# A change to a kernel

A Trainium2 kernel in Tile. Each change is traced through the code before it is run; then its result is given, and at the end why.

## The inputs

From the reference program:

~~~python
D_MODEL = 1024
BATCH = 1
SEQ = 512
DEPTH = 1
MIX_WIDTH = D_MODEL
HEAD_DIM = 64
ATTN_WIDTH = MIX_WIDTH // 2
N_Q_HEADS = ATTN_WIDTH // HEAD_DIM
N_KV_HEADS = 2
KV_GROUP = N_Q_HEADS // N_KV_HEADS
KV_WIDTH = N_KV_HEADS * HEAD_DIM
WINDOW = 128
ATTN_BLOCK = 128
LRU_WIDTH = MIX_WIDTH - ATTN_WIDTH
LRU_BLOCKS = 8
LRU_BLOCK_W = LRU_WIDTH // LRU_BLOCKS
CONV_WIDTH = 4
LRU_C = 8.0
IN_SPLITS = [ATTN_WIDTH, ATTN_WIDTH + KV_WIDTH, ATTN_WIDTH + 2 * KV_WIDTH, ATTN_WIDTH + 2 * KV_WIDTH + LRU_WIDTH]
IN_COLS = ATTN_WIDTH + 2 * KV_WIDTH + 2 * LRU_WIDTH
N_EXPERTS = 32
TOP_K = 4
D_EXPERT = D_MODEL
SWIGLU_LIMIT = 7.0
SWIGLU_ALPHA = 1.702
MOE_BLOCK = 256
EPS = 1e-6
kernel_name = "hymba_griffin_swa_sink_moe_adaln"
_drawn_inputs = setup_inputs
def setup_inputs(seed: int = 0) -> dict:
    key = jax.random.key(seed)
    ks = jax.random.split(key, 26)
    L, D, E, F = DEPTH, D_MODEL, N_EXPERTS, D_EXPERT
    nrm = lambda k, shape, s: jax.random.normal(k, shape, jnp.float32) * s
    a0 = jax.random.uniform(ks[13], (L, LRU_WIDTH), jnp.float32, minval=0.9, maxval=0.999)
    root = a0 ** (1.0 / LRU_C)
    return {
        "x": nrm(ks[0], (BATCH, SEQ, D), 1.0),
        "c": nrm(ks[1], (BATCH, D), 1.0),
        "w_ada": nrm(ks[2], (L, D, 6 * D), 0.5 * D ** -0.5),
        "b_ada": nrm(ks[3], (L, 6 * D), 0.02),
        "g_mix": 1.0 + nrm(ks[4], (L, D), 0.05),
        "w_in": nrm(ks[5], (L, D, IN_COLS), D ** -0.5),
        "conv_w": nrm(ks[6], (L, CONV_WIDTH, LRU_WIDTH), CONV_WIDTH ** -0.5),
        "conv_b": nrm(ks[7], (L, LRU_WIDTH), 0.02),
        "w_rg_a": nrm(ks[8], (L, LRU_BLOCKS, LRU_BLOCK_W, LRU_BLOCK_W), LRU_BLOCK_W ** -0.5),
        "b_rg_a": nrm(ks[9], (L, LRU_BLOCKS, LRU_BLOCK_W), 0.02),
        "w_rg_x": nrm(ks[10], (L, LRU_BLOCKS, LRU_BLOCK_W, LRU_BLOCK_W), LRU_BLOCK_W ** -0.5),
        "b_rg_x": nrm(ks[11], (L, LRU_BLOCKS, LRU_BLOCK_W), 0.02),
        "lru_lambda": jnp.log(root) - jnp.log1p(-root),
        "sinks": nrm(ks[12], (L, N_Q_HEADS), 0.5),
        "g_attn_out": 1.0 + nrm(ks[14], (L, ATTN_WIDTH), 0.05),
        "g_lru_out": 1.0 + nrm(ks[15], (L, LRU_WIDTH), 0.05),
        "w_out": nrm(ks[16], (L, MIX_WIDTH, D), MIX_WIDTH ** -0.5),
        "g_ffn": 1.0 + nrm(ks[17], (L, D), 0.05),
        "w_router": nrm(ks[18], (L, D, E), D ** -0.5),
        "b_router": nrm(ks[19], (L, E), 0.01),
        "w_gu": nrm(ks[20], (L, E, D, 2 * F), D ** -0.5),
        "b_gu": nrm(ks[21], (L, E, 2 * F), 0.02),
        "w_down": nrm(ks[22], (L, E, F, D), F ** -0.5),
        "b_down": nrm(ks[23], (L, E, D), 0.02),
        "g_final": 1.0 + nrm(ks[24], (D,), 0.05),
    }
def setup_inputs(seed=0):
    import zlib
    import numpy as np
    out = dict(_drawn_inputs(seed))
    spreads = {}
    factors = {'b_rg_a': 33.232,
     'b_rg_x': 7.266,
     'sinks': 8.0,
     'b_router': 3.459,
     'b_gu': 8.0,
     'b_down': 8.0}
    for name, (base, spread) in spreads.items():
        noise = np.random.default_rng([zlib.crc32(name.encode()), seed]).standard_normal(out[name].shape)
        drawn = base * np.exp(spread * noise) if base else spread * noise
        out[name] = __import__('jax').numpy.asarray(drawn.astype(out[name].dtype))
    for name, factor in factors.items():
        out[name] = (out[name] * factor).astype(out[name].dtype)
    return out
~~~

## The kernel

This version passes the check below. Parts that the changes do not touch are left out, as marked.

~~~python
from contextlib import ExitStack
import concourse.bass as bass
import concourse.tile as tile
from concourse import mybir
from concourse._compat import with_exitstack
FT = mybir.dt.float32
BF = mybir.dt.bfloat16
FR = mybir.dt.float32r
I32 = mybir.dt.int32
U32 = mybir.dt.uint32
AF = mybir.ActivationFunctionType
OP = mybir.AluOpType
# ... lines 13 to 16 left out
S = 512
D = 1024
NT = 4
KD = 8
HD = 64
NE = 32
# ... lines 23 to 25 left out
NSLOT = 21
DEPTH = 4
EARLY = 6
# ... lines 29 to 32 left out
def block_kernel(ctx, tc, x, c, w_ada, b_ada, g_mix, w_in, conv_w, conv_b, w_rg_a, b_rg_a, w_rg_x,
# ... lines 34 to 36 left out
    V, A, PE, G = nc.vector, nc.scalar, nc.tensor, nc.gpsimd
    MS = bass.MemoryType
    keep = ctx.enter_context(tc.tile_pool(name="keep", bufs=1))
    wk = ctx.enter_context(tc.tile_pool(name="work", bufs=1))
    ring = ctx.enter_context(tc.tile_pool(name="ring", bufs=1))
    dram = ctx.enter_context(tc.tile_pool(name="dram", bufs=1, space=MS.DRAM))
    h2_d = dram.tile([S, D], FT, name="h2_d")
    x1_d = dram.tile([S * 4, 256], FT, name="x1_d")
    mod_d = dram.tile([2, 2 * D], FT, name="mod_d")
    ctx.enter_context(tc.manual_schedule())
    psp = ctx.enter_context(tc.tile_pool(name="psum", bufs=1, space=MS.PSUM))
    pall = psp.tile([128, 8, 512], FT, name="pall")
    turn = {"b": 0, "t": 0, "s": 0}
    def bank():
        turn["b"] = (turn["b"] + 1) % 6
        return pall[:, turn["b"], :]
    def tr():
        turn["t"] ^= 1
        return pall[:, 6 + turn["t"], :]
    def slot(i, name="wc"):
        return ring.tile([128, 2048], FT, name=name, tag=f"r{i}")
    class Carve:
        def __init__(self, i):
            self.t, self.o = slot(i, f"small{i}"), 0
        def tile(self, shape, dt, name=None, **kw):
            n = 1
            for d in shape[1:]:
                n *= d
            w = n if dt != BF else n // 2
            v = self.t[:shape[0], self.o:self.o + w]
            self.o += (w + 7) // 8 * 8
            assert self.o <= 2048, name
            v = v if dt == FT else v.bitcast(dt)
            if len(shape) == 3:
                v = v.rearrange("p (a b) -> p a b", a=shape[1])
            if len(shape) == 4:
                v = v.rearrange("p (a b c) -> p a b c", a=shape[1], b=shape[2])
            return v
    pa, pb, pc, pm = [Carve(i) for i in (17, 18, 19, 20)]
    a4 = [wk.tile([128, D], FT, name=f"a{i}") for i in range(NA4)]
    a4 += [pc.tile([128, D], FT) for i in range(NA4, 7)]
    xg = wk.tile([128, D], FT, name="xg")
    gt1 = wk.tile([128, KD, 128], FT, name="gt1", tag="xT", bufs=1).rearrange("p k n -> p (k n)")
    kT0 = wk.tile([128, 512], FT, name="kT", tag="bg", bufs=1)
    vv = pb.tile([128, 512], FT, name="vv").rearrange("p (t n) -> p t n", t=NT)
    def s2():
        turn["s"] ^= 1
        i = turn["s"]
        return a4[4 + i // 2][:, (i % 2) * 512:(i % 2) * 512 + 512]
# ... lines 86 to 89 left out
    for r0, ap in ((R_C, r128(c)), (R_GMIX, r128(g_mix)), (R_SH, r128(b_ada)[:16])):
        A.dma_start(rows[r0:r0 + ap.shape[0]], ap)
    xs = a4[:4]
    for tb in range(NT):
        nc.sync.dma_start(xs[tb], x[0, tb * 128:(tb + 1) * 128, :])
    def load_ada(g, k, i):
        w = slot(i)
        nc.sync.dma_start(w, w_ada[0, k * 128:(k + 1) * 128, g * 2048:(g + 1) * 2048])
        return w
    def load_cols(i, s):
        w = slot(s).rearrange("p (k n) -> p k n", k=KD)
        nc.sync.dma_start(w, w_in[0, :, i * 256:(i + 1) * 256].rearrange("(k p) n -> p k n", p=128))
        return w
    def load_first(j):
        ws = []
        for h in range(2):
            w = slot(2 + 2 * j + h).rearrange("p (k n) -> p k n", k=KD)
# ... lines 107 to 117 left out
    jp = pb.tile([128, 128], I32, name="jp")
    G.iota(jp, pattern=[[1, 128]], base=0, channel_multiplier=-1)
# ... lines 120 to 122 left out
    G.memset(xg[:, 512:], 0.0)
# ... lines 124 to 126 left out
    wr = pb.tile([128, KD, NE], FT, name="wr")
    brb = pm.tile([128, NE], FT, name="brb")
    btg = keep.tile([128, 768], FT, name="btg")
    def rep_rows(dst, src, off, dims, n=32):
        G.dma_start(dst, bass.AP(tensor=src.tensor, offset=src.offset + off, ap=[[0, n]] + dims))
    for r0, ap in (
# ... lines 133 to 136 left out
        G.dma_start(rows2[r0 - 32:r0 - 32 + ap.shape[0]], ap)
# ... lines 138 to 142 left out
    for nm, src in (("a", w_rg_a), ("x", w_rg_x)):
        G.dma_start(wg[nm], src[0].rearrange("(b two) i j -> (two i) b j", two=2))
# ... lines 145 to 149 left out
    A.activation(xg[:, 0:32], ones, AF.Sqrt)
    cols = pm.tile([128, R_END], FT, name="cols")
    def turn_rows(src, r0, n):
        pt = tr()
        PE.transpose(pt[:, :n], src, ident[:n, :n])
# ... lines 155 to 161 left out
    def rstd_of(dst, ssq, n, w, E=V):
        v = wk.tile([128, w], FT, name="rv", tag=f"rv{w}", bufs=2)
        q = wk.tile([128, w], FT, name="rq", tag=f"rq{w}", bufs=2)
        V.tensor_scalar(v, ssq, 1.0 / n, EPS, op0=OP.mult, op1=OP.add)
        A.activation(q, v, AF.Sqrt)
# ... lines 167 to 170 left out
        E.tensor_mul(dst, q, v)
    ssq = pm.tile([128, NT, 2], FT, name="ssq")
    rs1 = pm.tile([128, NT], FT, name="rs1")
    hts = [slot(i, "hT").rearrange("p (k n) -> p k n", k=4) for i in range(2)]
# ... lines 175 to 177 left out
    def split(h, l, v, E=V):
        A.activation(h, v, AF.Copy)
        E.tensor_tensor(l, v, h, op=OP.subtract)
    def parts(i, sh, sl):
        hi[i], lo[i] = [slot(s, "wp").rearrange("p (k n) -> p k n", k=KD).bitcast(FR) for s in (sh, sl)]
# ... lines 183 to 186 left out
    def split_part(i, k0, k1, E=V):
        split(hi[i][:, k0:k1, :], lo[i][:, k0:k1, :], wi[i][:, k0:k1, :], E)
# ... lines 189 to 194 left out
    def hcol(k, sl=slice(0, S)):
        return hhs[k // 4][:, k % 4, sl], hls[k // 4][:, k % 4, sl]
    mrow0 = [xg[:, i * 256:i * 256 + 256] for i in range(2)]
    mcol0 = pb.tile([128, 2, 2], FT)
    pconv = [pall[:, i, :] for i in range(4)]
    sh1c = pm.tile([128, KD], FT, name="sh1c")
    g1c = pm.tile([128, KD], FT, name="g1c")
# ... lines 202 to 205 left out
    def ada12(g, k0, k1):
        p = tr()
        for k in range(k0, k1):
            for j in range(4):
                PE.matmul(p[32 * j:32 * j + 32], cols[:, R_C + k:R_C + k + 1].to_broadcast([128, 32]),
                          sent[g, k][:, j * 512:j * 512 + 512], start=(k == k0), stop=(k == k1 - 1),
                          tile_position=(0, 32 * j))
        V.tensor_add(mrow[:, g - 1, :], p, mrow[:, g - 1, :])
    def ada0(j):
        p = pall[:, 6 + j % 2, 0:256]
        for k in range(KD):
            for h in range(2):
                g = 2 * h + k % 2
                PE.matmul(p[32 * g:32 * g + 32], cols[:, R_C + k:R_C + k + 1].to_broadcast([128, 32]),
                          wa0[j][h][:, k, :], start=(k < 2), stop=(k >= KD - 2), tile_position=(0, 32 * g))
        A.activation(mrow0[j % 2], p, AF.Copy)
    def scaled(j):
        m = mrow0[j % 2]
        p = pall[:, 6 + j % 2, 256:].rearrange("p (i n) -> p i n", i=2)
# ... lines 225 to 229 left out
        ks = slice(2 * j, 2 * j + 2)
        V.tensor_tensor(sh1c[:, ks], p[:, 0:2], cols[:, R_SH + 2 * j:R_SH + 2 * j + 2], op=OP.add)
        V.tensor_tensor(g1c[:, ks], p[:, 2:4], cols[:, R_SC + 2 * j:R_SC + 2 * j + 2], op=OP.add)
        V.tensor_mul(g1c[:, ks], g1c[:, ks], cols[:, R_GMIX + 2 * j:R_GMIX + 2 * j + 2])
        for k in (2 * j, 2 * j + 1):
            h = hhs[k // 4][:, k % 4, :]
            A.activation(h, hT(k), AF.Identity, scale=g1c[:, k:k + 1], bias=sh1c[:, k:k + 1])
            V.tensor_scalar(hT(k), hT(k), g1c[:, k:k + 1], sh1c[:, k:k + 1], op0=OP.mult, op1=OP.add)
            V.tensor_tensor(hls[k // 4][:, k % 4, :], hT(k), h, op=OP.subtract)
    def recurrent(j, bs):
        for b in bs:
            for k in (2 * j, 2 * j + 1):
                mm3(pconv[b], *wcol(3 + b // 2, k, b % 2 * 128), *hcol(k), k == 0, k == KD - 1)
    pk = pall[:, 4, :]
    pv = pall[:, 5, :]
    def keys_values(j):
        for k in (2 * j, 2 * j + 1):
            mm3(pk, *wcol(2, k, 0), *hcol(k), k == 0, k == KD - 1)
            mm3(pv, *wcol(2, k, 128), *hcol(k), k == 0, k == KD - 1)
    def log_decay():
        V.tensor_scalar(t0, lam, -1.0, None, op0=OP.mult)
        V.tensor_tensor(t0, t0, lam, op=OP.min)
        A.activation(t0, t0, AF.Exp)
# ... lines 253 to 265 left out
    def transposed(dst, src, second=None, nxt=tr):
        for q in range(2):
            p = nxt().rearrange("p (k n) -> p k n", k=4)
            for i in range(4):
                k = 4 * q + i
                PE.transpose(p[:, i, :], src[:, k * 128:(k + 1) * 128], ident)
            if q and second:
                second.tensor_copy(dst(q), p)
            else:
                A.activation(dst(q), p, AF.Copy)
    def halves(q, sh, sl):
        hhs[q], hls[q] = [slot(s, "hp").rearrange("p (k n) -> p k n", k=4).bitcast(FR) for s in (sh, sl)]
    xn = a4[4:7] + [gt1]
    for t0_, t1_ in ((0, 1), (1, 2), (2, 4)):
        for tb in range(t0_, t1_):
            A.activation(xn[tb], xs[tb], AF.Square, accum_out=ssq[:, tb, 0:1])
# ... lines 282 to 284 left out
    for tb in range(NT):
        ts = slice(tb * 128, tb * 128 + 128)
        transposed(lambda q: hts[q][:, :, ts], xn[tb], V, lambda q=[]: q.append(0) or pall[:, (2 * tb + len(q) + 5) % 8, :])
# ... lines 288 to 325 left out
    ident4 = pm.tile([128, NE], FT, name="ident4")
    V.tensor_reduce(ident4, ident.rearrange("p (g e) -> p e g", g=4), axis=AX.X, op=OP.add)
    iota_e = pm.tile([128, NE], FT, name="iota_e")
    G.iota(iota_e, pattern=[[1, NE]], base=0, channel_multiplier=0, allow_small_or_imprecise_dtypes=True)
    tri = pm.tile([128, 128], BF, name="tri")
    V.tensor_scalar(tri, jp, 0, None, op0=OP.is_gt)
    oneb = pm.tile([128, 128], BF, name="oneb")
    V.memset(oneb, 1.0)
    posm = keep.tile([128, NT, NE], FT, name="posm")
    vals = keep.tile([128, NT, NE, 5], BF, name="vals")
    cnt = keep.tile([1, NE], I32, name="cnt")
    slots = keep.tile([128, 256], BF, name="slots")
    G.iota(slots, pattern=[[1, 256]], base=1, channel_multiplier=0,
           allow_small_or_imprecise_dtypes=True)
    rep = keep.tile([128, 128], BF, name="rep")
    repi = a4[4][:, :512].rearrange("p (t n) -> p t n", t=4)
    tmask = keep.tile([128, 4], FT, name="tmask")
    G.iota(repi, pattern=[[32, 4], [0, 4], [1, 32]], base=0, channel_multiplier=-1,
           allow_small_or_imprecise_dtypes=True)
    V.tensor_scalar(repi, repi, 0.0, None, op0=OP.is_equal)
    V.tensor_reduce(tmask, repi[:, :, :32], axis=AX.X, op=OP.add)
    reps = a4[4][:, 512:640]
# ... lines 348 to 353 left out
    G.iota(pcol, pattern=[[0, 1]], base=0, channel_multiplier=4, allow_small_or_imprecise_dtypes=True)
    V.tensor_copy(vals[:, :, :, 0], pcol[:, :, None].to_broadcast([128, NT, NE]))
# ... lines 356 to 374 left out
    G.dma_start(brb, bcast_rows(b_router, NE))
    for j in range(4):
        G.dma_start(btg[32 * j:32 * j + 32, :512].rearrange("e (two n) -> e two n", two=2),
                    b_gu[0].rearrange("e (two j n) -> e two j n", two=2, j=4)[:, :, j, :])
        G.dma_start(btg[32 * j:32 * j + 32, 512:], b_down[0, :, j * 256:(j + 1) * 256])
    for k in range(4, KD):
        send(1, k)
    def proj(col, p=None):
        p = bank() if p is None else p
        for k in range(KD):
            mm3(p, *wcol(col // 256, k, col % 256), *hcol(k), k == 0, k == KD - 1)
        return p
    def t8(i, name):
        return slot(i, name).rearrange("p (b n) -> p b n", b=4)
    xc, va, vi = t8(14, "xc"), t8(6, "va"), t8(7, "vi")
    def conv(b):
# ... lines 391 to 393 left out
        for j in range(3):
            V.scalar_tensor_tensor(xc[:, b, 3 - j:], p[:, :S - 3 + j], cw(j), xc[:, b, 3 - j:],
                                   op0=OP.mult, op1=OP.add)
    def gates(b):
# ... lines 398 to 404 left out
        A.activation(va[:, b, :], pr, AF.Sigmoid, bias=cols[:, R_BA + b:R_BA + b + 1])
        A.activation(vi[:, b, :], pi, AF.Sigmoid, bias=cols[:, R_BX + b:R_BX + b + 1])
# ... lines 407 to 409 left out
    for i in range(4):
        A.activation(kT[i // 2][i % 2 * HD:i % 2 * HD + HD], pk[i // 2 * HD:i // 2 * HD + HD], AF.Copy)
    vT = a4[5][:, :512]
    A.activation(vT, pv, AF.Copy)
# ... lines 414 to 423 left out
    def qproj(m):
        p = proj(m * 128)
        A.activation(qT[:, m, :], p, AF.Copy)
# ... lines 427 to 430 left out
    A.activation(vv, pt, AF.Copy)
# ... lines 432 to 440 left out
    for k in range(6, KD):
        send(2, k)
    for b in range(4):
        A.activation(hl[:, b, :], va[:, b, :], AF.Tanh, scale=ncoef[:, b:b + 1])
        V.tensor_scalar(hl[:, b, :], hl[:, b, :], 0.0, None, op0=OP.max)
    for b in range(4):
        A.activation(hl[:, b, :], hl[:, b, :], AF.Sqrt)
        V.tensor_mul(vi[:, b, :], vi[:, b, :], hl[:, b, :])
    def lru(b):
        A.activation(va[:, b, :], va[:, b, :], AF.Exp, scale=coef[:, b:b + 1])
# ... lines 451 to 458 left out
    g2c, sh2c = [keep.tile([128, KD], FT, name=n) for n in ("g2c", "sh2c")]
    gt2 = keep.tile([128, 256], FT, name="gt2")
    wr2 = pm.tile([128, KD, NE], FT, name="wr2")
# ... lines 462 to 466 left out
    def scores(qb):
        tsl = slice(qb * 128, (qb + 1) * 128)
        k0 = max(qb - 1, 0)
        nk = qb - k0 + 1
        off = 2 - nk
        sc = slot((1, 8)[qb % 2], "sc").rearrange("p (h a n) -> p h a n", h=8, a=2)
        pq = [pall[:, i, :].rearrange("p (i a n) -> p i a n", i=2, a=2) for i in range(4)]
        for g in range(4):
            if g % 2 == 0:
                yield
            for i in range(2):
                sl = slice(i * HD, (i + 1) * HD)
                PE.matmul(pq[g // 2 * 2 + i][:, g % 2, off:, :], qT[sl, g, tsl], kT[g // 2][sl, k0 * 128:(qb + 1) * 128],
# ... lines 480 to 482 left out
        for g in range(4):
            V.scalar_tensor_tensor(sc.rearrange("p (c g i) a n -> p c i g a n", c=2, g=2)[:, g // 2, g % 2, :, off:, :],
                                   pq[g][:, :, off:, :], HD ** -0.5,
                                   rel[:, None, off:, :].to_broadcast([128, 2, nk, 128]),
# ... lines 487 to 493 left out
    def softmax(qb):
        sc, st, off = SC[qb]
        for h in range(8):
            A.activation(sc[:, h, off:, :], sc[:, h, off:, :], AF.Exp, bias=st[:, 0, h:h + 1],
                         accum_out=st[:, 2, h:h + 1])
        A.activation(st[:, 1, :], st[:, 1, :], AF.Exp)
    def probs(qb):
# ... lines 501 to 503 left out
        V.tensor_tensor(sc[:, 0:4, off:, :], sc[:, 0:4, off:, :],
                        st[:, 3, 0:4, None, None].to_broadcast([128, 4, 2 - off, 128]), op=OP.mult)
        for h in range(4, 8):
            G.tensor_scalar(sc[:, h, off:, :], sc[:, h, off:, :], st[:, 3, h:h + 1], 0.0, op0=OP.mult, op1=OP.add)
    def values(qb, fill):
        sc, st, off = SC[qb]
        po_ = pall[:, 5, :]
        pts = {}
        steps = [(c_, a) for c_ in range(2) for a in range(off, 2)]
        for n in range(len(steps) + 1):
            if n < len(steps):
# ... lines 515 to 519 left out
                A.activation(pts[n], pp, AF.Copy)
# ... lines 521 to 528 left out
    def merge(qb, at):
        tsl = slice(qb * 128, (qb + 1) * 128)
        V.tensor_tensor(attnT[:, :, tsl], at, cols[:, R_GA:R_GA + 4, None].to_broadcast([128, 4, 128]),
                        op=OP.mult)
        sq = a4[5][:, 512:].rearrange("p (h n) -> p h n", h=4)
        A.activation(sq, at, AF.Square)
    def merged(qb, E=G):
        tsl = slice(qb * 128, (qb + 1) * 128)
        sq = a4[5][:, 512:].rearrange("p (h n) -> p h n", h=4)
# ... lines 538 to 540 left out
    lsq = a4[6][:, 512:]
    asq = xg[:, 0:512]
    def gelu(b):
# ... lines 544 to 546 left out
        A.activation(t, t, AF.Tanh)
# ... lines 548 to 564 left out
    def router_weights():
        yield
        V.tensor_tensor(wr2, wr, g2c[:, :, None].to_broadcast([128, KD, NE]), op=OP.mult)
        p = tr()
        for k in range(KD):
            if k == 4:
                yield
            PE.matmul(p[:, :NE], sh2c[:, k:k + 1].to_broadcast([128, 128]), wr[:, k, :],
                      start=(k == 0), stop=(k == KD - 1))
        V.tensor_add(brb, p[:, :NE], brb)
        yield
    woh, wol = {}, {}
    def parts_out(i, sh, sl):
        woh[i], wol[i] = [slot(s, "wop").rearrange("p (k n) -> p k n", k=2).bitcast(FR) for s in (sh, sl)]
# ... lines 579 to 584 left out
    def load_out(*which):
        for i in which:
            w = slot((9, 11, 12, 11)[i]).rearrange("p (k n) -> p k n", k=2)
# ... lines 588 to 594 left out
    def gate(m):
        p = pall[:, 4, :]
        for k in range(KD):
            mm3(p, *wcol(5 + m // 2, k, m % 2 * 128), *hcol(k), k == 0, k == KD - 1)
            if k in (1, 3):
                yield
        A.activation(gx, p, AF.Copy)
        A.activation(gts[m % 2], p, AF.Square)
# ... lines 603 to 617 left out
    gx = xg[:, 512:]
    gts = (a4[6][:, :512], a4[5][:, :512])
    def run_all(g):
        for _ in g:
            pass
# ... lines 623 to 627 left out
    run_all(scores(0))
# ... lines 629 to 631 left out
    run_all(scores(1))
# ... lines 633 to 637 left out
    run_all(gate(0))
    def after(qb, at):
        g = gelu(qb)
        softmax(qb + 1)
        next(g)
        merge(qb, at)
        if qb == 1:
            scale_out(1)
        probs(qb + 1)
        run_all(g)
        merged(qb)
    s = skip(scores(2))
    at = values(0, s)
    V.tensor_copy(sh2c, mod_cols(pb, "m2", 1)[1])
    V.tensor_copy(g2c, mod_cols(pb, "m3", 2)[0])
    after(0, at)
    run_all(s)
    run_all(gate(1))
    scale_out(0, G)
    s = skip(scores(3))
    at = values(1, s)
    after(1, at)
    run_all(s)
    parts_out(0, 15, 13)
    split_out(0, 0)
    run_all(gate(2))
# ... lines 664 to 672 left out
    at = values(2, gate_split())
# ... lines 674 to 676 left out
    after(2, at)
    run_all(router_weights())
    load_out(3)
    run_all(g3)
    run_all(gelu(3))
# ... lines 682 to 697 left out
    at = values(3, wout_1())
# ... lines 699 to 703 left out
    for i, sq in enumerate((asq, lsq)):
# ... lines 705 to 711 left out
    lg = pm.tile([128, NT, NE], FT, name="lg")
    tv = pm.tile([128, NT, 8], FT, name="tv")
    tix = pm.tile([128, NT, 8], U32, name="tix")
    sel4 = pm.tile([128, NT, TOPK, NE], FT, name="sel4")
    selb = pm.tile([128, NT, NE], BF, name="selb")
    x1 = xs
    ts_ = slot(8, "ts").rearrange("p (i n) -> p i n", i=4)
    ts_ = [ts_[:, i, :] for i in range(4)]
    turn["t4"] = 0
    h2T = slot(1, "h2T").rearrange("p (b k n) -> p b k n", b=2, k=KD)
    def assemble(tb, i):
        xt = x1[tb]
        for n in range(2):
            nsl = slice(n * 512, (n + 1) * 512)
            V.scalar_tensor_tensor(xt[:, nsl], po[tb, i, n], rsh[:, i, tb:tb + 1], xt[:, nsl],
                                   op0=OP.mult, op1=OP.add)
            if i:
                A.activation(ts_[turn["t4"]], xt[:, nsl], AF.Square, accum_out=ssq[:, tb, n:n + 1])
                turn["t4"] = (turn["t4"] + 1) % 3
    def normed(tb, E=V):
        V.tensor_add(ssq[:, tb, 0:1], ssq[:, tb, 0:1], ssq[:, tb, 1:2])
        rstd_of(rs1[:, tb:tb + 1], ssq[:, tb, 0:1], D, 1, E)
    def scaled_rows(tb):
        h2 = a4[4 + tb % 3]
        A.activation(h2, x1[tb], AF.Copy, scale=rs1[:, tb:tb + 1])
        return h2
    def store(tb):
        G.dma_start(h2_d[tb * 128:(tb + 1) * 128, :], scaled_rows(tb))
    def store_last():
        nc.sync.dma_start(h2_d[384:512, :], h2_last)
        for tb in (2, 3):
            store_x(tb, nc.sync)
    def store_x(tb, E):
        E.dma_start(x1_d.rearrange("(t j) n -> t (j n)", j=4)[tb * 128:(tb + 1) * 128, :], x1[tb])
    def turned(tb):
        xT = h2T[:, tb % 2]
        transposed(lambda q: xT[:, 4 * q:4 * q + 4, :], x1[tb])
    def router(tb):
        xT = h2T[:, tb % 2]
        p = bank() if tb + 1 < NT else pall[:, 3, :]
        for k in range(KD):
            g = k % 4
            PE.matmul(p[32 * g:32 * g + 32, :128], wr2[:, k, :], xT[:, k, :], start=(k < 4), stop=(k >= 4),
                      tile_position=(0, 32 * g))
        lt = ts_[3][:, tb * 128:tb * 128 + 128]
        A.activation(lt, p[:, :128], AF.Copy)
        lgp[tb] = (p[:, 128:128 + NE], lt)
    def summed(tb):
        p, lt = lgp[tb]
        PE.matmul(p, lt, ident4, start=True, stop=True)
        lgp[tb] = p
    lgp = {}
    def choose(tb):
        V.scalar_tensor_tensor(lg[:, tb, :], lgp[tb], rs1[:, tb:tb + 1], brb, op0=OP.mult, op1=OP.add)
        V.max(tv[:, tb, :], lg[:, tb, :])
        V.max_index(tix[:, tb, :], tv[:, tb, :], lg[:, tb, :])
        V.tensor_tensor(sel4[:, tb], iota_e[:, None, :].to_broadcast([128, TOPK, NE]),
                        tix[:, tb, :TOPK, None].to_broadcast([128, TOPK, NE]), op=OP.is_equal)
        V.tensor_reduce(selb[:, tb], sel4[:, tb].rearrange("p k e -> p e k"), axis=AX.X, op=OP.max)
    def place(tb):
        for u in range(tb):
# ... lines 773 to 800 stand in the diff
            wout(3, 0)
    wout(0, 1)
    pp = pall[:, 1, :(NT + 1) * NE].rearrange("p (t e) -> p t e", e=NE)
    pick = xg[:, :512].rearrange("p (t n) -> p t n", t=NT)
    def placed(tb, E=G):
        place(tb)
        V.scalar_tensor_tensor(posm[:, tb], pp[:, tb], 1.0, selb[:, tb], op0=OP.add, op1=OP.mult)
        E.tensor_scalar(pick[:, tb], slots[:, :128], posm[:, tb, 0:1], rs1[:, tb:tb + 1],
                        op0=OP.is_equal, op1=OP.mult)
    def hot(oh, e, c, tb):
        V.tensor_scalar(oh[:, tb], slots, 256.0 * c, posm[:, tb, e:e + 1], op0=OP.add, op1=OP.is_equal)
    def hot_tile(at):
        return at[:, :NT * 128].bitcast(BF).rearrange("p (t n) -> p t n", t=NT)
    px = [pall[:, i, :].rearrange("p (k n) -> p k n", k=4) for i in (4, 2)]
    def picked(tb, *qs):
        for k in [4 * q + i for q in qs or (0, 1) for i in (3, 2, 1, 0)]:
            PE.matmul(px[k // 4][:, k % 4, :], x1[tb][:, k * 128:(k + 1) * 128], pick[:, tb],
                      start=(tb == 0 and k % 4 == 3), stop=(tb == NT - 1 and k % 4 == 0))
    for tb in range(NT - 1):
        wout(tb + 1, 1, (0,))
        if tb:
            router(tb - 1)
        if tb == 2:
            placed(0)
        wout(tb + 1, 1, (1,))
        if tb:
            summed(tb - 1)
        assemble(tb, 1)
        normed(tb)
        if tb == 1:
            choose(0)
        turned(tb)
        if tb < 2:
            store(tb)
            store_x(tb, G)
    router(2)
    assemble(3, 1)
    choose(1)
    picked(0, 1)
    turned(3)
    summed(2)
    placed(1, V)
    normed(3, G)
    picked(0, 0)
    choose(2)
    router(3)
    picked(1, 0)
    summed(3)
    placed(2, V)
    picked(1, 1)
    choose(3)
    h2f = h2T.rearrange("p b k n -> p (b k n)")
    OH = {e: hot_tile(h2f[:, 512 * i:512 * i + 512]) for i, e in enumerate((1, 0, 2))}
    some = [(tb, e) for tb in range(NT) for e in (1, 0, 2)]
# ... lines 855 to 864 left out
    bias(0)
    picked(3)
    V.tensor_copy(cnt, pp[0:1, NT, :])
    hots(8)
    xt_ = new("xT")
    for k in range(KD):
        if k < 4:
            A.activation(xt_[:, k, :], px[k // 4][:, k % 4, :], AF.Identity, scale=g2c[:, k:k + 1], bias=sh2c[:, k:k + 1])
        else:
            V.tensor_scalar(xt_[:, k, :], px[k // 4][:, k % 4, :], g2c[:, k:k + 1], sh2c[:, k:k + 1],
# ... lines 875 to 877 left out
    gsel = pm.tile([128, NT, NE], FT, name="gsel")
    def gates_of():
        V.tensor_tensor(ge, tv[:, :, :TOPK], tv[:, :, 0:1].to_broadcast([128, NT, TOPK]), op=OP.subtract)
        A.activation(ge, ge, AF.Exp)
        V.tensor_reduce(gs, ge, axis=AX.X, op=OP.add)
        V.reciprocal(gs, gs)
        V.tensor_tensor(ge, ge, gs[:, :, None].to_broadcast([128, NT, TOPK]), op=OP.mult)
        V.tensor_tensor(sel4, sel4, ge[:, :, :, None].to_broadcast([128, NT, TOPK, NE]), op=OP.mult)
        V.tensor_reduce(gsel, sel4.rearrange("p t k e -> p t e k"), axis=AX.X, op=OP.add)
        gres = pm.tile([128, NT, NE], FT, name="gres")
        for i in range(3):
            src = gres if i else gsel
            V.tensor_copy(vals[:, :, :, 2 + i], src)
            if i < 2:
                V.tensor_sub(gres, src, vals[:, :, :, 2 + i])
    state = {"i": 0}
    part = lambda i: a4[i].rearrange("p (t n) -> p t n", t=4)
    flat = lambda i: a4[i]
    INFO, XT, GI, XROW = {}, {}, {}, {}
    def prep(e, c, oh, own=None, bk=5, tbs=range(NT)):
        mk = (lambda n: own[n]) if own else new
        for tb in tbs:
            hot(oh, e, c, tb)
        yield
        where(e, c, oh, mk, bk)
        yield
        yield from spots(e, c, mk)
    def spots(e, c, mk):
        p, g1 = INFO[e, c]
        PE.matmul(p[:, 16:56], rep, g1.rearrange("p b t c -> p (b t c)"), start=True, stop=True)
        p2 = p[:, 16:56].rearrange("p (b t c) -> p b t c", b=2, t=4)
        f, si = mk("f"), mk("si")
        V.tensor_copy(f[:, 0], p2[:, :, :, 1])
        V.scalar_tensor_tensor(si, p2[:, :, :, 0], jcol, f[:, 0], op0=OP.add, op1=OP.add)
        V.tensor_copy(f[:, 1], p2[:, :, :, 3])
        V.tensor_tensor(f[:, 1], f[:, 1], p2[:, :, :, 2], op=OP.add)
        V.tensor_tensor(f[:, 1], f[:, 1], p2[:, :, :, 4], op=OP.add)
        INFO[e, c] = (si, f)
        yield
    def where(e, c, oh, mk, bk):
        p = pall[:, bk, 0:56]
        for b in range(2):
            for tb in range(NT):
                PE.matmul(p[:, 5 * b:5 * b + 5], oh[:, tb, 128 * b:128 * b + 128], vals[:, tb, e, :],
                          start=(tb == 0), stop=(tb == NT - 1))
        p3 = p[:, 0:10].rearrange("p (b c) -> p b c", b=2)
        i1 = mk("i1")
        gi = GI[e, c] = mk("gi")
        V.tensor_reduce(i1, p3[:, :, 0:2], axis=AX.X, op=OP.add)
        V.tensor_scalar(gi, i1, 0.25, 1024.0, op0=OP.mult, op1=OP.add)
        g1 = mk("g1")
        V.tensor_tensor(g1, p3[:, :, None, :].to_broadcast([128, 2, 4, 5]),
                        tmask[:, None, :, None].to_broadcast([128, 2, 4, 5]), op=OP.mult)
        INFO[e, c] = (p, g1)
    def gather(e, b, x_, reg=None):
        XROW[e, b] = x_
        def rows(p0, p1):
            G.indirect_dma_start(out=x_[p0:p1], out_offset=None, in_=h2_d,
                                 in_offset=bass.IndirectOffsetOnAxis(
                                     ap=GI[e, b // 2][p0:p1, b % 2:b % 2 + 1], axis=0),
                                 bounds_check=S - 1, oob_is_err=False)
        if reg is None:
            return rows(0, 128)
        with tc.If(reg > 128 * b + 64) as cmp:
            rows(0, 128)
        with cmp.Else():
            with tc.If(reg > 128 * b + 32) as small:
# ... lines 945 to 970 stand in the diff
            nc.sync.dma_start(w.rearrange("p (k n) -> p k n", k=2),
                              w_down[0, e, i * 256:(i + 1) * 256, :].rearrange("(k p) n -> p k n", p=128))
            for h in range(2):
                WD[e].append(w[:, h * D:(h + 1) * D].rearrange("p (j n) -> p j n", j=4))
    pg = lambda b, t: pall[:, 2 + t % 2 if b else t, :]
    pd = lambda t: pall[:, 4 + t % 2, 0:256]
    def xpose(e, b, xT):
        turn_x(e, b, xT)
        scale_x(e, b, xT, 0, 4)
    def scale_x(e, b, xT, k0, k1):
        p = pall[:, 0 if b else 6, :].rearrange("p (k n) -> p k n", k=4)
        for k in range(k0, k1):
            A.activation(xT[:, k, :], p[:, k, :], AF.Identity, scale=g2c[:, k:k + 1], bias=sh2c[:, k:k + 1])
    def turn_x(e, b, xT):
        x_ = XROW[e, b]
        for q in range(2):
            p = pall[:, (0 if b else 6) + q, :].rearrange("p (k n) -> p k n", k=4)
            for i in range(4):
                k = 4 * q + i
                PE.transpose(p[:, i, :], x_[:, k * 128:(k + 1) * 128], ident)
            if q:
                ks = slice(4, 8)
                V.tensor_tensor(xT[:, ks, :], p, g2c[:, ks, None].to_broadcast([128, 4, 128]), op=OP.mult)
# ... lines 994 to 1026 stand in the diff
        A.activation(sg, ga, AF.Sigmoid, scale=1.702)
        V.tensor_scalar(up, up, -7.0, 7.0, op0=OP.max, op1=OP.min)
        V.tensor_tensor(ga, ga, sg, op=OP.mult)
        V.scalar_tensor_tensor(ga, up, 1.0, ga, op0=OP.add, op1=OP.mult)
    def hpose(dst, src, bk, t0, t1, h=0):
        p = pall[:, bk, :].rearrange("p (t c n) -> p t c n", t=2, c=2)[:, h:h + t1 - t0]
        for t in range(t0, t1):
            for c_ in range(2):
                PE.transpose(p[:, t - t0, c_, :], src[:, t, c_ * 128:(c_ + 1) * 128], ident)
        A.activation(dst.rearrange("p t (c n) -> p t c n", c=2)[:, t0:t1], p, AF.Copy)
    def dn(e, ht, t, k0=0, k1=KD):
        w = WD[e]
        h4 = ht.rearrange("p t (c n) -> p t c n", c=2)
        for k in range(k0, k1):
# ... lines 1041 to 1049 stand in the diff
                                  in_=y, in_offset=None, bounds_check=S * 4 - 1, oob_is_err=False,
# ... lines 1051 to 1187 stand in the diff
    for tb in range(NT):
        xo.append(wchunk())
        (nc.sync, A)[tb % 2].dma_start(xo[tb][:, :D], x1_d.rearrange("(t j) n -> t (j n)", j=4)[tb * 128:(tb + 1) * 128, :])
    ss = wk.tile([128, NT], FT, name="ss")
    rs = wk.tile([128, NT], FT, name="rs")
    A.activation(rs, tmask, AF.Sqrt)
    for tb in range(NT):
        A.activation(pall[:, 2 * tb:2 * tb + 2, :].rearrange("p b n -> p (b n)"), xo[tb][:, :D], AF.Square,
                     accum_out=ss[:, tb:tb + 1])
        if tb < 3:
            (V, G, G)[tb].tensor_tensor(xo[tb][:, D:], xo[tb][:, :D], gf[:, :D], op=OP.mult)
        if tb % 2 == 0:
            continue
        rstd_of(rs[:, tb - 1:tb + 1], ss[:, tb - 1:tb + 1], D, 2)
        for u in (tb - 1, tb):
            if u < 3:
                V.tensor_scalar(xo[u][:, D:], xo[u][:, D:], rs[:, u:u + 1], None, op0=OP.mult)
            else:
                V.scalar_tensor_tensor(xo[u][:, D:], xo[u][:, :D], rs[:, u:u + 1], gf[:, :D],
                                       op0=OP.mult, op1=OP.mult)
            nc.sync.dma_start(out[0, u * 128:(u + 1) * 128, :], xo[u][:, D:])
_INS = ['x', 'c', 'w_ada', 'b_ada', 'g_mix', 'w_in', 'conv_w', 'conv_b', 'w_rg_a', 'b_rg_a', 'w_rg_x',
        'b_rg_x', 'lru_lambda', 'sinks', 'g_attn_out', 'g_lru_out', 'w_out', 'g_ffn', 'w_router',
        'b_router', 'w_gu', 'b_gu', 'w_down', 'b_down', 'g_final']
_OUTS = [((1, 512, 1024), 'float32')]
def kernel(**inputs):
    import numpy as _np
    import concourse.bacc as _bacc
    import concourse.tile as _tile
    from concourse import mybir as _mybir
    from concourse.bass_utils import run_bass_kernel_spmd as _run
    nc = _bacc.Bacc("TRN2", target_bir_lowering=False, num_devices=1)
    arrays, args = {}, []
    for name in _INS:
        a = _np.ascontiguousarray(inputs[name])
        arrays[f"in_{name}_dram"] = a
        args.append(nc.dram_tensor(f"in_{name}_dram", a.shape, _mybir.dt.from_np(a.dtype), kind="ExternalInput").ap())
    for i, (shape, dtype) in enumerate(_OUTS):
        dt = _mybir.dt.from_np(_np.dtype(dtype))
        args.append(nc.dram_tensor(f"out_{i}_dram", shape, dt, kind="ExternalOutput").ap())
    with _tile.TileContext(nc) as tc:
        block_kernel(tc, *args)
    r = _run(nc, [arrays], core_ids=[0])
    return r.results[0]["out_0_dram"]
~~~

## The check

Each version is built for the chip and then run in the instruction-level simulator with its race detector on. The run must end, and the outputs must be finite and agree with the reference within bounds. A version can fail by a data race, a semaphore race, a deadlock, NaN or inf, wrong values, a read of memory that it has not written, or a refusal by the build. The simulator fills memory that was never written with NaN and refuses most reads of bytes that still belong to an earlier tile. Tile gives a tile its slot at its first write; tiles of one tag take their slots in the order in which the code first writes them, while other ready work may be reordered; a deadlock over slots is found when the kernel is built. The race detector takes semaphore waits and drains, with what follows from them, as order. Queue order serves between TensorE's matmuls and transposes, except in the row-tile case below; on another engine it does not order a compute instruction's write after an earlier compute instruction's read, whatever the distance. It also counts as data races, when nothing orders them, two engines on one PSUM bank and 32-partition quadrant, reads included; two matmuls from different row tiles of one tiling mode into one bank and quadrant; and two Pool instructions in which different Q7 cores both read or both write the same 16 partitions, the cores being counted from each operand's start partition. A wait on an engine's compute instruction covers its earlier compute instructions. Most reads of SBUF or PSUM bytes last written under another tensor's name are refused, padding included.

## Change 1, to the kernel above

~~~diff
--- before.py
+++ after.py
@@ -773,28 +773,25 @@
             PE.matmul(pp[:, tb, :], oneb, selb[:, u, :], start=(u == 0), stop=(u == NT - 1))
         if tb < NT:
             PE.matmul(pp[:, tb, :], tri, selb[:, tb, :], start=(tb == 0), stop=True)
-    KINDS = {"g1": ([128, 2, 4, 5], BF, 4), "i1": ([128, 2], FT, 2), "gi": ([128, 2], I32, 4),
+    KINDS = {"g1": ([128, 2, 4, 5], BF, 3), "i1": ([128, 2], FT, 1), "gi": ([128, 2], I32, 3),
              "f": ([128, 2, 2, 4], FT, 5), "si": ([128, 2, 4], I32, 5),
              "xT": ([128, KD, 128], FT, 1), "bg": ([128, 512], FT, 1)}
-    def new(name):
+    def new(name, tag=None):
         shape, dt, bufs = KINDS[name]
-        return wk.tile(shape, dt, name=name, tag=name, bufs=bufs)
+        return wk.tile(shape, dt, name=name, tag=tag or name, bufs=1 if tag else bufs)
     BIAS = {}
     bd_ = wk.tile([128, 256], FT, name="bd")
     BD = [bd_] * NE
-    def spread(e, p, dst, src, copy=True):
+    def spread(e, p, dst, src):
         for j in range(4):
             PE.matmul(p[32 * j:32 * j + 32], ident[:, 32 * j + e:32 * j + e + 1].to_broadcast([128, 32]),
                       src, start=True, stop=True, tile_position=(0, 32 * j))
-        if copy:
-            A.activation(dst, p, AF.Copy)
-    def bias(e, copy=True):
+        A.activation(dst, p, AF.Copy)
+    def bias(e, bk=5):
         BIAS[e] = new("bg")
-        spread(e, pall[:, 5], BIAS[e], btg[:, :512], copy)
-    def bias_copy(e):
-        A.activation(BIAS[e], pall[:, 5], AF.Copy)
+        spread(e, pall[:, bk], BIAS[e], btg[:, :512])
     def bias2(e):
-        spread(e, pall[:, 1, :256], BD[e], btg[:, 512:])
+        spread(e, pall[:, 5, :256], BD[e], btg[:, 512:])
     for tb in range(NT):
         assemble(tb, 0)
         if tb == 0:
@@ -945,26 +942,26 @@
                 rows(0, 64)
             with small.Else():
                 rows(0, 32)
-    ORDER = (17, 14, 7, 12, 18, 11, 15, 13, 10, 9, 6, 2, 3, 4, 5, 16, 0, 8, 1, 19, 20)
+    ORDER = (17, 14, 7, 12, 18, 11, 15, 13, 10, 9, 6, 2, 3, 4, 5, 16, 0, 8, 1, 20)
     def wchunk():
         state["i"] += 1
-        return slot(ORDER[(state["i"] - 1) % NSLOT])
+        return slot(ORDER[(state["i"] - 1) % len(ORDER)])
     WG, WD = {}, {}
     paces = []
     def paced(w):
         if len(paces) >= DEPTH:
             nc.sync.value_load(paces[-DEPTH].bitcast(I32)[0:1, 0:1])
         paces.append(w)
-    def load(e, k0=0):
+    def load_gu(e, k0=0, k1=KD):
         if k0 == 0:
-            WG[e], WD[e] = [], []
-        for k in range(k0, KD):
-            if e == 1 and k == EARLY and k0 == 0:
-                return
+            WG[e] = []
+        for k in range(k0, k1):
             w = wchunk()
             paced(w)
             nc.sync.dma_start(w, w_gu[0, e, k * 128:(k + 1) * 128, :])
             WG[e].append(w.rearrange("p (two j n) -> p j two n", two=2, j=4))
+    def load_down(e):
+        WD[e] = []
         for i in range(4):
             w = wchunk()
             paced(w)
@@ -994,33 +991,22 @@
                 V.tensor_tensor(xT[:, ks, :], xT[:, ks, :], sh2c[:, ks, None].to_broadcast([128, 4, 128]),
                                 op=OP.add)
         XT[e, b] = xT
-    def nest(r, b, body, after=None, ahead=None):
+    def nest(r, b, body):
         with tc.If(r > 128 * b + 32):
             body(1)
             with tc.If(r > 128 * b + 64):
                 body(2)
                 with tc.If(r > 128 * b + 96):
-                    if ahead:
-                        with tc.If(r > 128 * b + 128) as cmp:
-                            ahead()
-                            body(3)
-                            after()
-                        with cmp.Else():
-                            body(3)
-                    else:
-                        body(3)
-                        if after:
-                            with tc.If(r > 128 * b + 128):
-                                after()
+                    body(3)
     def gu(e, b, t, k0=0, k1=KD):
         xT, w = XT[e, b], WG[e]
         for k in range(k0, k1):
             for j in range(4):
                 PE.matmul(pg(b, t)[32 * j:32 * j + 32], xT[:, k, 32 * t:32 * t + 32], w[k][:, j],
                           start=(k == 0), stop=(k == KD - 1), tile_position=(0, 32 * j))
-    def act(e, b, tiles, t):
+    def act(e, b, h, t):
         bg, p = BIAS[e], pg(b, t)
-        ga, up, sg = (h[:, t] for h in tiles)
+        ga, up, sg = h[:, t], TU[:, t % 2], TU[:, 2 + t % 2]
         V.tensor_tensor(ga, p[:, 0:256], bg[:, 0:256], op=OP.add)
         V.tensor_tensor(up, p[:, 256:512], bg[:, 256:512], op=OP.add)
         V.tensor_scalar(ga, ga, 7.0, None, op0=OP.min)
@@ -1041,9 +1027,9 @@
             for j in range(4):
                 PE.matmul(pd(t)[32 * j:32 * j + 32], h4[:, t, k % 2, 32 * (k // 2):32 * (k // 2) + 32],
                           w[k][:, j], start=(k == 0), stop=(k == KD - 1), tile_position=(0, 32 * j))
-    def put(e, b, y, t):
+    def put(e, b, t):
         si, f = INFO[e, b // 2]
-        y = y[:, t]
+        y = Y[:, t % 2]
         V.tensor_tensor(y, pd(t), BD[e], op=OP.add)
         V.scalar_tensor_tensor(y, y, f[:, 1, b % 2, t:t + 1], gt2, op0=OP.mult, op1=OP.mult)
         st = G.indirect_dma_start(out=x1_d, out_offset=bass.IndirectOffsetOnAxis(ap=si[:, b % 2, t:t + 1], axis=0),
@@ -1051,137 +1037,111 @@
                                   compute_op=OP.add)
         tc.declare_no_dep(st.ins, group=f"sc{e}", reason="an expert's slots have rows of their own")
         tc.add_to_no_dep_group(f"sc{e}", st.ins)
-    GA, HB = {b: part(i) for b, i in enumerate((0, 4, 3, 3))}, {b: part(i) for b, i in enumerate((0, 4, 1, 2))}
-    TU = (part(1), part(2))
-    T3 = (part(2), bd_[:, None, :].to_broadcast([128, 4, 256]))
-    def gate_up(e, r, own, between):
-        h0 = part(0)
-        def tile(b, tmp=TU):
-            def body(t):
-                gu(e, b, t, 0 if b else 4)
-                act(e, b, (GA[b],) + tmp, t)
-            return body
-        def second():
-            xpose(e, 1, XT[e, 0])
-            gu(e, 1, 0)
+    H = [part(0), part(2)]
+    TU, Y = part(1), part(3)
+    GA = {b: part(3 + b) for b in (1, 2, 3)}
+    T_HOT = flat(3)[:, 512:]
+    def gate_up(e, r, between):
+        def tile(t):
+            gu(e, 0, t)
+            act(e, 0, H[e % 2], t)
+        ks = (0, 2, 6, 8) if e else (0, 7, 8, 8)
+        for i in range(3):
+            gu(e, 0, 0, ks[i], ks[i + 1])
+            if i < 2:
+                between()
+        act(e, 0, H[e % 2], 0)
+        nest(r, 0, tile)
+    def down(e, r):
+        def tile(t):
+            dn(e, H[e % 2], t)
+            put(e, 0, t)
+        tile(0)
+        nest(r, 0, tile)
+    def further(e, r, own):
+        def blocks(body):
+            body(1)
             with tc.If(r > 256):
-                run_all(prep(e, 1, hot_tile(a4[2]), own, 1))
-                gather(e, 2, a4[3])
-            act(e, 1, (GA[1],) + TU, 0)
-            nest(r, 1, tile(1))
+                body(2)
+                with tc.If(r > 384):
+                    body(3)
+        def tiles(b, body):
+            body(0)
+            nest(r, b, body)
+        def products(b):
+            def tile(t):
+                gu(e, b, t)
+                act(e, b, GA[b], t)
+            xpose(e, b, XT[e, 0])
+            tiles(b, tile)
+        def turned(b):
+            hpose(GA[b], GA[b], 0, 0, 2)
+            hpose(GA[b], GA[b], 1, 2, 4)
+        def sums(b):
+            def tile(t):
+                dn(e, GA[b], t)
+                put(e, b, t)
+            tiles(b, tile)
+        with tc.If(r > 128):
             with tc.If(r > 256):
-                xpose(e, 2, XT[e, 0])
-                gu(e, 2, 0)
-                turned(1)
-                act(e, 2, (GA[2],) + TU, 0)
-                nest(r, 2, tile(2))
-                with tc.If(r > 384):
-                    turned(2)
-                    gather(e, 3, a4[3])
-                    xpose(e, 3, XT[e, 0])
-                    gu(e, 3, 0)
-                    act(e, 3, (GA[3],) + T3, 0)
-                    nest(r, 3, tile(3, T3))
-                turned_last(r)
-        k1 = 4 if e else 8
-        def first():
-            gu(e, 0, 0, k1, 8)
-            act(e, 0, (h0,) + TU, 0)
-        gu(e, 0, 0, 0, k1 - 1)
-        between()
-        gu(e, 0, 0, k1 - 1, k1)
-        between()
-        with tc.If(r > 32) as cmp:
-            gu(e, 0, 1, 0, 4)
-            with tc.If(r > 64):
-                gu(e, 0, 2, 0, 4)
-                with tc.If(r > 96):
-                    gu(e, 0, 3, 0, 4)
-            first()
-            tile(0)(1)
-            with tc.If(r > 64):
-                tile(0)(2)
-                with tc.If(r > 96):
-                    tile(0)(3)
-                    with tc.If(r > 128):
-                        second()
-        with cmp.Else():
-            first()
-    def turned(b):
-        hpose(HB[b], GA[b], 0, 0, 2)
-        hpose(HB[b], GA[b], 1, 2, 4)
-    def turned_last(r):
-        with tc.If(r > 384) as cmp:
-            turned(3)
-        with cmp.Else():
-            turned(2)
-    def turned_second(r):
-        with tc.If(r <= 256):
-            turned(1)
-    def down(e, r):
-        def tile(b):
-            def body(t):
-                dn(e, HB[b], t)
-                put(e, b, part(3), t)
-            return body
-        def block(b):
-            tile(b)(0)
-            nest(r, b, tile(b), (lambda: block(b + 1)) if b < 3 else None)
-        nest(r, 0, tile(0), lambda: block(1), lambda: turned_second(r))
-    load(0)
-    load(1)
+                run_all(prep(e, 1, hot_tile(T_HOT), own, 1))
+                gather(e, 2, flat(5))
+                gather(e, 3, flat(6))
+            blocks(products)
+            blocks(turned)
+            blocks(sums)
+    load_gu(0)
+    load_gu(1, 0, EARLY)
     store_last()
     XT[0, 0] = xt_
     count = lambda e: nc.values_load(cnt[0:1, e:e + 1], engines=WORKERS, min_val=0, max_val=S)
     rn = count(0)
+    rp = None
+    def second_rows(e):
+        with tc.If(G.value_load(cnt[0:1, e:e + 1], min_val=0, max_val=S) > 128):
+            gather(e, 1, flat(4))
     for e in range(NE):
-        if e and e + 1 < NE:
-            load(e + 1)
-        own = {n: new(n) for n in ("g1", "i1", "gi", "f", "si")}
+        own = {n: new(n, n + "x") for n in ("g1", "i1", "gi", "f", "si")}
         r = rn
-        def second_rows():
-            with tc.If(G.value_load(cnt[0:1, e:e + 1], min_val=0, max_val=S) > 128):
-                gather(e, 1, a4[3])
         if e:
-            second_rows()
-        prs = [prep(e + 2, 0, hot_tile(a4[4]))] if e + 2 < NE else []
+            if e + 1 < NE:
+                gather(e + 1, 0, xg, G.value_load(cnt[0:1, e + 1:e + 2], min_val=0, max_val=S))
+            second_rows(e)
+        prs = [prep(e + 2, 0, hot_tile(T_HOT))] if e + 2 < NE else []
         if e == 0:
             prs = [prep(u, 0, OH[u], None, bk, ()) for u, bk in ((1, 5), (0, 7), (2, 4))]
         for pr in prs:
             next(pr)
         if e == 0:
             gates_of()
-        h0 = part(0)
         def between():
             for pr in prs:
                 next(pr, None)
             if e == 0 and (1, 0) not in XROW:
                 gather(1, 0, xg)
-                second_rows()
+                second_rows(0)
                 nc.sync.value_load(xg.bitcast(I32)[0:1, 0:1])
-                load(1, EARLY)
-        gate_up(e, r, own, between)
+                load_gu(1, EARLY)
+        gate_up(e, r, between)
         for pr in prs:
             run_all(pr)
         if e + 1 < NE:
-            turn_x(e + 1, 0, xt_)
-            scale_x(e + 1, 0, xt_, 0, 2)
-            bias(e + 1, False)
-        hpose(h0, h0, 4, 0, 1)
+            rn = count(e + 1)
+        if e:
+            down(e - 1, rp)
+        load_down(e)
+        further(e, r, own)
+        if e + 2 < NE:
+            load_gu(e + 2)
         if e + 1 < NE:
-            bias_copy(e + 1)
-            scale_x(e + 1, 0, xt_, 2, 4)
+            turn_x(e + 1, 0, new("xT"))
+            scale_x(e + 1, 0, XT[e + 1, 0], 0, 4)
+            bias(e + 1, 4)
         bias2(e)
-        if e + 1 < NE:
-            rn = count(e + 1)
-        if e + 2 < NE:
-            gather(e + 2, 0, xg, G.value_load(cnt[0:1, e + 2:e + 3], min_val=0, max_val=S))
-        dn(e, h0, 0, 0, 4)
-        hpose(h0, h0, 0, 1, 3)
-        hpose(h0, h0, 1, 3, 4, 1)
-        dn(e, h0, 0, 4, 8)
-        put(e, 0, part(3), 0)
-        down(e, r)
+        hpose(H[e % 2], H[e % 2], 2, 0, 2)
+        hpose(H[e % 2], H[e % 2], 3, 2, 4)
+        rp = r
+    down(NE - 1, rp)
     gf = wchunk()
     nc.sync.dma_start(gf[:, :D], bcast_rows(g_final, D))
     xo = []
~~~

### Trace

1. The diff, hunk by hunk.
- KINDS: bufs of g1 4→3, i1 2→1, gi 4→3; `new` takes a tag, and a tagged tile gets bufs=1. `spread` always copies; `bias` takes a bank; `bias2` moves from bank 1 to bank 5.
- ORDER loses slot 19 (20 entries, modulo `len(ORDER)`); `load` splits into `load_gu` and `load_down`.
- `nest` loses `after` and `ahead`; `act` uses `TU[:, t % 2]` and `TU[:, 2 + t % 2]`.
- `put` writes `Y[:, t % 2]`.
- New views: H = a4[0], a4[2]; TU = a4[1]; Y = a4[3]; GA = a4[4..6]; T_HOT = a4[3][:, 512:]. New `gate_up`, `down`, `further`. `down` runs one expert late. `own` tiles take "x" tags. xT is a new tile on each trip.

2. Ring order. The count i goes up by one per `wchunk()`, and the ORDER index is (i-1) mod 20.
- gu0: i=1-8; gu1: 9-14, then 15-16 inside `between`.
- Trip 0: down0 17-20, gu2 21-28.
- Trip 1: down1 29-32, gu3 33-40.
- Trip 2: down2 41-44, gu4 45-52.

Does a chunk take a slot whose readers depend on that chunk?
- gu2 reuses the gu0 slots, which `gate_up(0)` and `further(0)` read earlier in the trace.
- down1 reuses i=9-12 (gu1), and `load_down(1)` comes after `gate_up(1)` but before `further(1, ...)`. This is step 3.
- gu3 (33-40) reuses 13-16 (gu1) and 17-20 (down0). `down(0)` and `further(1)` are traced before it, so these release.

3. `load_down(1)` against `further(1)`.
- i=29..32 gives indices 8..11, which are slots 10, 9, 6, 2. i=9..12 gives the same indices, and these hold `WG[1][0..3]`.
- `slot` is `ring.tile(..., tag=f"r{i}")` in a pool with bufs=1, so each tag has one slot. The new tile gets it at its first write, the w_down DMA, only once the old tile is released, after all its accessors.
- `further(1, r, own)` is traced after `load_down(1)`. Its `products(b)` calls `gu(e, b, t)`, which reads `w[k][:, j]` of `WG[1]` for k=0..7. So the release of the old r10 tile depends on instructions inside `with tc.If(r > 128):`.
- In the same outer If, `blocks(sums)` calls `dn(e, GA[b], t)` with `w = WD[e]`, and this reads the new r10, r9, r6 and r2 tiles.
- A Tile If block is scheduled as one unit, and nothing outside interleaves with it. The w_down DMA stands outside the If. It has to finish before the block because the block reads it. It has to start after the block because the block holds the last read of the slot's previous tile.
- That is a cycle: DMA → If block → release of `WG[1][0]` → DMA. It exists in the traced program whatever value `r` takes at run time.

4. Does the count hold on other trips?
- Trip 0: down0 takes indices 16..19 (slots 0, 8, 1, 20), not used earlier by the ring. No gu0 slot is among them, so trip 0 is free of this cycle.
- Steady state: the allocation order is gu(e), down(e-1), gu(e+1), down(e), with sizes 8, 4, 8, 4. All of gu(e) is live through `further(e)`, gu(e+1) is already loaded, and down(e-1) sits between them in ring order. The span from the start of gu(e) to the end of down(e) is 24 chunks for 20 slots.
- Check at e=2: gu2 = 21-28, down1 = 29-32, gu3 = 33-40, down2 = 41-44. down2 has indices 0..3, the same as i=21..24, which are `WG[2][0..3]`. The same cycle recurs.
- At e=1 the span is gu1 9-16, down0 17-20, gu2 21-28, down1 29-32: 24 chunks again.
- e=30: `load_gu(31)` was issued on trip 29, so the span is still 24.
- e=31: no gu32 exists, so the span is 8+4+4 = 16 and fits.
- A 21-slot ring would not cover 24 either, so the removal of slot 19 is not what decides this.

5. Slot 1 at i=19 (down0). `h2T = slot(1, "h2T")` holds the `OH` views, which `where` reads in the first `between()` of trip 0. `load_down(0)` follows `gate_up(0)`, so those reads come earlier in the trace and the slot is released. Slot 20 at i=20 is `pm`. Its last printed readers in this stretch are in `gates_of`, also traced before `load_down(0)`.

6. Tag xT, bufs=1. `turn_x(e + 1, 0, new("xT"))` writes a new tile after `further(e)`. That block is the last user of `XT[e, 0]` through `xpose(e, b, XT[e, 0])`. `XT[e, b] = xT` stores the new tile before `scale_x` fetches `XT[e + 1, 0]`. Every reader of the old tile precedes the new write.

7. Tag bg, bufs=1. `bias(e + 1, 4)` writes after `further(e)`, whose `act` holds the last read of `BIAS[e]`. Bank 4 is also `pd(0)`; both are slices of the single tile `pall`, whose bank overlaps Tile tracks.

8. Small tags.
- Trip 0 runs three preps, for experts 1, 0 and 2. The three g1 tiles are written in `where` and read in the next `between()`, and bufs=3 holds them. Each i1 is read by `V.tensor_scalar(gi, i1, ...)` before the next `where`, so one slot serves.
- gi: GI[3] is written on trip 1 and needs one of three slots. GI[1] was read by `second_rows(1)` at the head of that trip, and GI[0] on trip 0, so a slot is free.
- f and si with 5 slots: INFO for e-1, e, e+1 and e+2 are live, which is four.
- The "x" tags are written and read only within `further(e)`.

9. `BD` is one tile, `bd_`. `down(e - 1, rp)` on trip e reads the bias that `bias2(e-1)` wrote at the end of trip e-1, which is right. But `further(e)` runs `put(e, b, t)`, reading `BD[e]`, before `bias2(e)`. For e≥1 and r > 128 it adds expert e-1's down bias. For e=0 and r > 128 no printed line has written `bd_` yet. This is a run-time fault that depends on the expert counts, whose mean is 512·4/32 = 64.

10. a4[4] in `further`. `gather(e, 1, flat(4))` fills it, `xpose` reads it, and `act` then writes GA[1] = part(4). For blocks 2 and 3, flat(5) and flat(6) follow the same pattern. T_HOT (columns 512 and up) does not overlap `Y[:, 0:2]` (columns 0-511).

11. PSUM groups. `gu(e, 0, 0, ...)` accumulates in bank 0 across the `between()` calls. Those write banks 5, 7 and 4 on trip 0 and bank 5 later. No `start=True` matmul falls into bank 0 while its group is open.

12. Weighing. The slot cycle of steps 3 and 4 is fixed by the trace order: one If block reads both the old and the new tile of tags r10, r9, r6 and r2, and the load between them lies outside the block. It appears first on trip 1 and on every trip through 30, independent of the data. A deadlock over slots is found at build time, before the stale or unwritten `bd_` of step 9 could be reached. The forecast is a deadlock reported when the kernel is built.

Verdict before the run: it deadlocks (chance of passing: 4 in 100).

### Result

The version deadlocked.

~~~text
DeadlockException: Deadlock detected!
Tile wc_3682 (needed by I-3685, InstDMACopy from kernel.py::968) is waiting for a slot of tag 'r10' of pool 'ring' (bufs=1); all of that tag's slots are held by wc_1853.
If the tiles on a line above must be live at the same time, raise bufs= for their tag or give some of them another tag.
  line 1188, in kernel: with _tile.TileContext(nc) as tc:
~~~

## Trying a fix

Steps 3 and 4 found this: wc_3682, written by the w_down copy at line 968, waits for r10, whose holder wc_1853 is WG[1][0]. The down weights need slots apart from the sixteen of gate-up; `down(e - 1, rp)` frees four in time. Step 9's late `bias2(e)` also needs moving.

~~~diff
--- before.py
+++ after.py
@@ -888,5 +888,5 @@
             if i < 2:
                 V.tensor_sub(gres, src, vals[:, :, :, 2 + i])
-    state = {"i": 0}
+    state = {"gu": 0, "down": 0}
     part = lambda i: a4[i].rearrange("p (t n) -> p t n", t=4)
     flat = lambda i: a4[i]
@@ -944,7 +944,8 @@
                 rows(0, 32)
     ORDER = (17, 14, 7, 12, 18, 11, 15, 13, 10, 9, 6, 2, 3, 4, 5, 16, 0, 8, 1, 20)
-    def wchunk():
-        state["i"] += 1
-        return slot(ORDER[(state["i"] - 1) % len(ORDER)])
+    RINGS = {"gu": ORDER[:16], "down": ORDER[16:]}
+    def wchunk(kind="gu"):
+        state[kind] += 1
+        return slot(RINGS[kind][(state[kind] - 1) % len(RINGS[kind])])
     WG, WD = {}, {}
     paces = []
@@ -964,5 +965,5 @@
         WD[e] = []
         for i in range(4):
-            w = wchunk()
+            w = wchunk("down")
             paced(w)
             nc.sync.dma_start(w.rearrange("p (k n) -> p k n", k=2),
@@ -1130,4 +1131,5 @@
         if e:
             down(e - 1, rp)
+        bias2(e)
         load_down(e)
         further(e, r, own)
@@ -1138,5 +1140,4 @@
             scale_x(e + 1, 0, XT[e + 1, 0], 0, 4)
             bias(e + 1, 4)
-        bias2(e)
         hpose(H[e % 2], H[e % 2], 2, 0, 2)
         hpose(H[e % 2], H[e % 2], 3, 2, 4)
~~~

Sixteen slots hold gu(e) and gu(e+1), and gu(e+2) follows further(e). Four hold down(e), loaded after down(e-1) has released them. First uses stay as before through down(0), and each pacing read precedes its slot's next write. The bias now follows its old readers and precedes further(e). Remaining risk lies in faults the build stop hid: three live counts per engine, a race around the in-place transposes, or values touched by left-out lines. Chance of passing: 77 in 100.

The patched version passed the check.

The run confirms that with the patch the build finishes and the whole check passes; the patched version was not run on a chip. The patch cures both the slot cycle and the late down bias. It gives up the single twenty-slot rotation: a `w_down` chunk can only take one of four slots, once `down(e - 1, rp)` has released it. The moved `bias2(e)` was not run alone, so the run does not prove it was needed.

## Why change 1 failed

The deciding rule is that an If block is scheduled as one unit, while a tile of a one-slot tag waits for the release of the tag's earlier tile. A load outside the block then cannot serve a block that reads both tiles. In the original kernel, `load(e)` took an expert's twelve chunks consecutively from 21 slots, so `WD[e]` never shared a tag with `WG[e]`.

On a chip. The build stops while the instructions are being ordered, so no program exists and nothing reaches a chip.

The trace in hindsight. Steps 3 and 4 decided it: the message bears out the cycle, and the counts recompute, 24 chunks for 20 slots and 16 at e=31.

The second fault, in step 9, is `put` reading `BD[e]` before `bias2(e)`. No run showed it, since the build stopped first. The patched version lacks it: `bias2(e)` follows `down(e - 1, rp)` and stands before `further(e, r, own)`, and the later `down(e, rp)` is traced before `bias2(e + 1)`.

Step 5 (last readers of `pm`) and step 9 (no earlier write of `bd_`) rested on printed lines only, with neighbouring lines left out.

To carry over. When loads into a ring of one-slot tags are reordered, number the chunks modulo the ring length. Then check that no `tc.If` block reads both the old and the new tile of a tag whose load stands outside the block.
